# A change to a kernel

A Trainium2 kernel in raw Bass. Each change is traced through the code before it is run; then its result is given, and at the end why.

## The inputs

From the reference program:

~~~python
D_MODEL = 1024
BATCH = 1
SEQ = 1024
DEPTH = 1
HEAD_DIM = 64
A_Q_HEADS = 8
A_KV_HEADS = 2
A_WIDTH = A_Q_HEADS * HEAD_DIM
A_KV_WIDTH = A_KV_HEADS * HEAD_DIM
WINDOW = 128
BLOCK = 128
B_WIDTH = 256
B_BLOCKS = 4
B_BLOCK_DIM = B_WIDTH // B_BLOCKS
CONV_WIDTH = 4
LRU_C = 8.0
C_HEADS = 4
C_WIDTH = C_HEADS * HEAD_DIM
DECAY_RANK = 32
AICL_RANK = 32
VRES_RANK = 16
C_SHIFT_WIDTH = 3 * C_WIDTH + DECAY_RANK + AICL_RANK
GN_EPS = 64e-5
D_MIX = A_WIDTH + B_WIDTH + C_WIDTH
SPLIT_SIZES = (A_WIDTH, A_KV_WIDTH, A_KV_WIDTH, A_WIDTH,
               B_WIDTH, B_WIDTH,
               C_SHIFT_WIDTH, C_WIDTH)
D_IN = sum(SPLIT_SIZES)
LN_EPS = 1e-5
ALPHA = (2 * DEPTH) ** 0.25
BETA = (8 * DEPTH) ** -0.25
_first_inputs = first_inputs
_narrow_inputs = first_inputs
DEPTH_2 = 2
N_META = 16
N_A_LAYERS = DEPTH_2 // 2
N_B_LAYERS = DEPTH_2 - N_A_LAYERS
CONV_W = 3
N_HEADS = 8
QK_NOPE_DIM = 128
QK_ROPE_DIM = 64
V_DIM = 128
Q_RANK = 384
KV_RANK = 256
ROPE_THETA = 10000.0
def setup_inputs(seed=0):
    out = dict(first_inputs(seed))
    for name, value in second_inputs(seed + 1).items():
        if name != "x":
            out[name + "_2"] = value
    return out
def setup_inputs(seed=0):
    import zlib
    import numpy as np
    out = dict(_drawn_inputs(seed))
    spreads = {}
    factors = {'attn_sinks': 3.372,
     'meta_tokens_2': 3.008,
     'norm_mix_g_2': 4.156,
     'norm_ffn_g_2': 5.323,
     'kv_norm_g_2': 8.0,
     'ckv_norm_g_2': 25.189,
     'cq_norm_g_2': 8.0,
     'final_norm_g_2': 7.955}
    for name, (base, spread) in spreads.items():
        noise = np.random.default_rng([zlib.crc32(name.encode()), seed]).standard_normal(out[name].shape)
        drawn = base * np.exp(spread * noise) if base else spread * noise
        out[name] = __import__('jax').numpy.asarray(drawn.astype(out[name].dtype))
    for name, factor in factors.items():
        out[name] = (out[name] * factor).astype(out[name].dtype)
    return out
~~~

## The kernel

This version passes the check below. Parts that the changes do not touch are left out, as marked.

~~~python
import numpy as np
import concourse.bass as bass
from concourse import mybir
from contextlib import ExitStack
F32 = mybir.dt.float32
I32 = mybir.dt.int32
U32 = mybir.dt.uint32
ALU = mybir.AluOpType
ACT = mybir.ActivationFunctionType
AX = mybir.AxisListType
P = 128
HALF = 64
# ... lines 13 to 61 left out
    def sb(self, name, shape, dt=F32):
        return self.ctx.enter_context(self.nc.sbuf_tensor(f"{self.name}__{name}", shape, dt))
# ... lines 64 to 85 left out
class ChunkParts:
    def __init__(self, nc, ph):
        self.z = ph.sb("z", [P, TL, 2, HALF])
        self.masks = ph.sb("masks", [P, 4, HALF])
        self.lowm = ph.sb("lowm", [P, HALF])
        self.ident = ph.sb("ident", [P, P])
        self.idh = ph.sb("idh", [P, HALF])
def front(nc, D, proj, values, kkb, bb, dlt, wc, vec, win, ck):
    with Phase(nc, "fr") as ph:
# ... lines 95 to 102 left out
        w2a2 = ph.sb("w2a2", [HALF, TL * P])
        muwa = ph.sb("muwa", [HALF, 1])
# ... lines 105 to 112 left out
        lo = proj[0:HALF, WA_T]
# ... lines 114 to 125 left out
        with nc.Block() as block:
            @block.sync
            def _(sp):
# ... lines 129 to 132 left out
                for m in range(2, FRONT_TILES):
                    sp.wait_ge(done, m - 1)
                    sp.dma_start(wbuf[:, m % 2], in_tile(D, ORDER[m])).then_inc(w_loaded[m % 2], 16)
                    if m == FRONT_TILES - 1:
                        sp.wait_ge(evac, K_AT)
                        sp.wait_ge(cum_done, 1)
                        for h in range(2):
                            sp.dma_start(proj[HALF * h:HALF * h + HALF, KS_T],
                                         proj[HALF - HALF * h:P - HALF * h, K_T]).then_inc(turned_k, 16)
# ... lines 142 to 147 left out
            def _(pool):
# ... lines 149 to 154 left out
                for w, name in ((wa, "lru_wa"), (wx, "lru_wx")):
                    for n in range(4):
                        h = n % 2
                        pool.dma_start(w[HALF * h:HALF * h + HALF, n // 2, HALF * h:HALF * h + HALF],
# ... lines 159 to 172 left out
                for n in range(4):
                    select(ck.masks[:, n], ALU.is_ge if n % 2 == 0 else ALU.is_gt, -1, 1, 0.0, HALF)
                select(ck.lowm[:], ALU.is_ge, -1, 1, 1.0, HALF)
# ... lines 176 to 178 left out
                select(ck.idh[:], ALU.not_equal, 1, -1, 1.0, -HALF)
                for n in range(4):
                    select(ck.masks[0:HALF, n], ALU.is_ge if n % 2 == 0 else ALU.is_gt, -1, 1)
                select(ck.lowm[0:HALF], ALU.is_ge, -1, 1, 1.0)
# ... lines 183 to 292 left out
            def _(dve):
# ... lines 294 to 302 left out
                for h in range(2):
                    v.hold(V.memset(ones2[HALF * h:HALF * h + HALF, HALF * h:HALF * h + HALF], 1.0))
# ... lines 305 to 323 left out
                shift(lo, bb[0:HALF, 0], muwa[:, 0:1])
# ... lines 325 to 389 left out
def window_attention(nc, D, proj, values, bonus, vec, win, ck):
    with Phase(nc, "swa") as ph:
# ... lines 392 to 408 left out
        with nc.Block() as block:
# ... lines 410 to 417 left out
            def _(pe):
                mm = nc.tensor.matmul
                def scores(w):
# ... lines 421 to 423 left out
                    for a in range(2):
                        for h in range(2):
                            hp = slice(HALF * h, HALF * h + HALF)
# ... lines 427 to 439 left out
                def mix(w, a):
# ... lines 441 to 444 left out
                    for b in range(first_key(w) // P, 2):
                        for h in range(2):
                            last = mm(o_ps[HALF * h:HALF * h + HALF, a, 0:P], values[:, n - 1 + b, HALF * g:HALF * g + HALF],
# ... lines 448 to 474 left out
            def _(act):
                def exponentials(w, a):
                    if a == 0:
                        act.wait_ge(maxed, w + 1)
                    lo = first_key(w)
                    for h in range(2):
                        last = nc.scalar.activation(pr[:, w % 2, h, a, lo:], sc[:, w % 2, h, a, lo:], ACT.Exp,
                                                    bias=nm[:, w % 2, h, a:a + 1], accum_out=ls[:, w % 2, h, a:a + 1])
                    if a:
                        last.then_inc(exped, 1)
                def evacuate(w, a):
                    act.wait_ge(turned, 2 * w + a + 1)
                    if w:
                        act.wait_ge(mixed, 2 * (w - 1) + a + 1)
                    b = first_key(w) // P
                    nc.scalar.copy(pT[:, a, :, b:], t_ps[:, a].rearrange("p (h b q) -> p h b q", h=2, b=2)[:, :, b:]
                                   ).then_inc(turned_out, 1)
                def evacuate_fill(u):
                    act.wait_ge(filled, u + 1)
                    nc.scalar.copy(proj[:, LATE[u // 2], 512 * (u % 2):512 * (u % 2) + 512], f_ps[:, u % 2]
                                   ).then_inc(filled_out, 1)
                for a in range(2):
                    exponentials(0, a)
                for w in range(UNITS):
                    for a in range(2):
                        if w + 1 < UNITS:
                            exponentials(w + 1, a)
                        evacuate(w, a)
                    if w % 4 == 1:
                        evacuate_fill(w // 4)
                act.wait_ge(filled_out, FILLS // KT)
                nc.scalar.activation(proj[:, LATE[0]:LATE[-1] + 1], proj[:, LATE[0]:LATE[-1] + 1], ACT.Silu)
            @block.vector
            def _(dve):
                v = Chain(dve, v_own)
                V = nc.vector
                v(V.tensor_copy(sc[:, :, :, :, 2 * P], win.sinks[:].rearrange("p (g a h) -> p g h a", g=2, a=2)))
                def heads_of(b, slot):
                    return b[:, slot].rearrange("p h a k -> p (h a) k")
                def biggest(w):
                    lo, slot = first_key(w), w % 2
                    dve.wait_ge(scored, w + 1)
                    V.scalar_tensor_tensor(
                        out=heads_of(sc, slot)[:, :, lo:2 * P], in0=s_ps[:].rearrange("p h (a k) -> p (h a) k", a=2)[:, :, lo:],
                        scalar=HEAD_SCALE, in1=win.mask[:, lo:].unsqueeze(1).to_broadcast([P, 4, 2 * P - lo]),
                        op0=ALU.mult, op1=ALU.add).then_inc(taken, 1)
                    dve.wait_ge(taken, w + 1)
                    v(V.tensor_reduce(mx[:, slot].rearrange("p h a -> p (h a)"), heads_of(sc, slot)[:, :, lo:], AX.X, ALU.max))
                    V.tensor_scalar(nm[:, slot], mx[:, slot], -1.0, None, ALU.mult).then_inc(maxed, 1)
                def norm(w):
                    slot = w % 2
                    dve.wait_ge(exped, w + 1)
                    v(V.reciprocal(rd[:, slot], ls[:, slot]))
                    for a in range(2):
                        for h in range(2):
                            p = pr[:, slot, h, a, first_key(w):2 * P]
                            last = V.tensor_scalar(p, p, rd[:, slot, h, a:a + 1], None, ALU.mult)
                    last.then_inc(normed, 1)
                def gate(w, a):
                    dve.wait_ge(mixed, 2 * w + a + 1)
                    out = proj[:, G_T + 2 * (w % 2) + a, P * (w // 2):P * (w // 2) + P]
                    V.tensor_tensor(out, out, o_ps[:, a, 0:P], ALU.mult).then_inc(gated, 1)
                biggest(0)
                biggest(1)
                norm(0)
                for w in range(UNITS):
                    if w + 2 < UNITS:
                        biggest(w + 2)
                    if w + 1 < UNITS:
                        norm(w + 1)
                    for a in range(2):
                        gate(w, a)
                dve.wait_ge(gated, 2 * UNITS)
def chunks(nc, D, proj, kkb, bb, bonus, wc, vec, ck, next_loads):
    U = 4
    ROUNDS = NCH // 2
    features = [lambda t: proj[:, R_T + t], lambda t: kkb[:, t], lambda t: bb[:, t], lambda t: proj[:, CK_T + t],
                lambda t: proj[:, CV_T + t]]
    R, A, B, K, V_IN = range(5)
    MV, A_, V_, K_, B_, N1, LT, N2, MT = range(9)
    SQ = 5
# ... lines 556 to 563 stand in the diff
        st = ph.sb("st", [P, U, 6])
        mv = ph.sb("mv", [P, U, 2])
        rs = ph.sb("rs", [P, U])
        eps = ph.sb("eps", [P, 1])
        yraw = ph.sb("yraw", [P, U, HALF])
        yn = ph.sb("yn", [P, U, HALF])
        yo = ph.sb("yo", [P, TL, 2, CHUNK])
        X = [ph.ps(f"x{u}", [P, 512]) for u in range(U)]
        Y = [ph.ps(f"y{u}", [P, 512]) for u in range(U)]
        (v_own, crossed, masked, tok_out, inv_init, sq_done, pw_out, mv_done, mv_out, inv_done, inv_out, tav_done, tav_out,
         gr_done, gr_out, hz_out, zx_done, z_out, z_done, y_out, var_ready, rooted, y_in, y_turned, weighed) = (
             ph.sem(n) for n in (
                 "v_own", "crossed", "masked", "tok_out", "inv_init", "sq_done", "pw_out", "mv_done", "mv_out", "inv_done",
                 "inv_out", "tav_done", "tav_out", "gr_done", "gr_out", "hz_out", "zx_done", "z_out", "z_done", "y_out",
                 "var_ready", "rooted", "y_in", "y_turned", "weighed"))
        def tile_of(u):
            return u % 2
        def chunk_of(u):
            return u // 2
        def columns(i, u):
            return slice(CHUNK * (2 * i + chunk_of(u)), CHUNK * (2 * i + chunk_of(u)) + CHUNK)
        def feature(i, u, n):
            return features[n](tile_of(u))[:, columns(i, u)]
        def blocks(bank, first, count=1):
            return bank[:, HALF * first:HALF * (first + count)]
        with nc.Block() as block:
            @block.sync
            def _(sp):
                next_loads(sp)
            @block.gpsimd
            def _(pool):
                for i in range(ROUNDS):
                    for u in range(U):
                        pool.wait_ge(masked, i * U + u + 1)
                        nc.gpsimd.tensor_tensor(inv[:, u], big[:, u, LT], idh[:], ALU.add).then_inc(inv_init, 1)
            @block.vector
            def _(dve):
                v = Chain(dve, v_own)
                V = nc.vector
                v(V.memset(eps[:], GN_EPS))
                def statistics(i):
                    dve.wait_ge(y_out, i * U + U)
                    for u in range(U):
                        v.hold(V.bn_stats(st[:, u], yraw[:, u]))
                    v.wait()
                    for u in range(U):
                        v.hold(V.bn_aggr(mv[:, u], st[:, u]))
                    v.wait()
                    dve.sem_inc(var_ready, 1)
                def normalize(i):
                    dve.wait_ge(rooted, i + 1)
                    v(V.reciprocal(rs[:], rs[:]))
                    for u in range(U):
                        V.tensor_scalar(yn[:, u], yraw[:, u], mv[:, u, 0:1], rs[:, u:u + 1], ALU.subtract,
                                        ALU.mult).then_inc(y_in, 1)
                def weigh(i, u):
                    t = tile_of(u)
                    V.scalar_tensor_tensor(out=yo[:, t, chunk_of(u)], in0=blocks(X[u], 4), scalar=vec[:, t, 8:9],
                                           in1=bonus[:, t, columns(i, u)], op0=ALU.mult, op1=ALU.add).then_inc(weighed, 1)
                def finish(i):
                    dve.wait_ge(weighed, i * U + U)
                    out = proj[:, G_T + 6:G_T + 8, 2 * CHUNK * i:2 * CHUNK * (i + 1)]
                    v(V.tensor_tensor(out, out, yo[:].rearrange("p t c k -> p t (c k)"), ALU.mult))
                for i in range(ROUNDS):
                    for u in range(U):
                        dve.wait_ge(crossed, i * U + u + 1)
                        V.tensor_tensor(big[:, u, N1:MT + 1], blocks(X[u], 0, 4).rearrange("p (a b) -> p a b", a=4), masks[:],
                                        ALU.mult)
                        V.tensor_tensor(pw[:, u, 0], blocks(Y[u], 0), lowm[:], ALU.mult).then_inc(masked, 1)
                    for u in range(U):
                        dve.wait_ge(mv_done, i * U + u + 1)
                        V.tensor_copy(big[:, u, MV], blocks(Y[u], 0)).then_inc(mv_out, 1)
# ... lines 636 to 642 stand in the diff
                        dve.wait_ge(gr_done, i * U + u + 1)
                        V.tensor_tensor(gr[:, u, 0], blocks(Y[u], 0), idh[:], ALU.add)
                        V.tensor_tensor(gr[:, u, 1], blocks(Y[u], 1), feature(i, u, R), ALU.add).then_inc(gr_out, 1)
                    for c in range(2):
                        for u in (2 * c, 2 * c + 1):
                            t = tile_of(u)
                            dve.wait_ge(hz_out, i * U + u + 1)
                            dve.wait_ge(zx_done, i * U + u + 1)
                            V.scalar_tensor_tensor(out=z[:, t, 1 - c], in0=blocks(X[u], 3),
                                                   scalar=wc[:, t, 2 * i + c:2 * i + c + 1], in1=hz[:, u], op0=ALU.mult,
                                                   op1=ALU.add).then_inc(z_out, 1)
                        if i:
                            for u in (2 * c, 2 * c + 1):
                                weigh(i - 1, u)
                    if i:
                        finish(i - 1)
                    statistics(i)
                normalize(ROUNDS - 1)
                for u in range(U):
                    dve.wait_ge(y_turned, u + 1)
                    weigh(ROUNDS - 1, u)
                finish(ROUNDS - 1)
            @block.scalar
            def _(act):
                for i in range(ROUNDS):
                    for u in range(U):
                        act.wait_ge(masked, i * U + u + 1)
                        nc.scalar.copy(big[:, u, A_:B_ + 1].rearrange("p a b -> p (a b)"), blocks(Y[u], 1, 4)).then_inc(tok_out, 1)
# ... lines 671 to 677 stand in the diff
                    for u in range(U):
                        n = 2 * i + chunk_of(u)
                        act.wait_ge(gr_done, i * U + u + 1)
                        nc.scalar.activation(hz[:, u], blocks(X[u], 2), ACT.Copy,
                                             scale=wc[:, tile_of(u), n:n + 1]).then_inc(hz_out, 1)
                    for u in range(U):
                        act.wait_ge(z_done, i * U + u + 1)
                        nc.scalar.copy(yraw[:, u], blocks(Y[u], 3)).then_inc(y_out, 1)
                    act.wait_ge(var_ready, i + 1)
                    nc.scalar.activation(rs[:], mv[:, :, 1], ACT.Sqrt, bias=eps[:]).then_inc(rooted, 1)
            @block.tensor
            def _(pe):
                def both(out, weights, moving, start=True, stop=True):
                    for h in range(2):
                        hp = slice(HALF * h, HALF * h + HALF)
                        last = nc.tensor.matmul(out[hp], weights[hp], moving[hp], start=start, stop=stop)
                    return last
                def turn_output(i, u):
                    pe.wait_ge(y_in, i * U + u + 1)
                    return both(blocks(X[u], 4), yn[:, u], idh[:])
                for i in range(ROUNDS):
                    for u in range(U):
                        if i:
                            pe.wait_ge(z_out, (i - 1) * U + u + 1)
                            pe.wait_ge(y_out, (i - 1) * U + u + 1)
                        if i > 1:
                            pe.wait_ge(weighed, (i - 2) * U + u + 1)
                        r, a, b, k, val = (feature(i, u, n) for n in (R, A, B, K, V_IN))
                        for n, (rows, cols) in enumerate(((b, r), (b, a), (k, r), (k, a))):
                            both(blocks(X[u], n), rows, cols)
                        both(blocks(Y[u], 0), a, b)
                        for n, src in enumerate((a, val, k, b)):
                            last = both(blocks(Y[u], 1 + n), src, idh[:])
                        last.then_inc(crossed, 1)
                    for u in range(U):
                        pe.wait_ge(masked, i * U + u + 1)
                        both(blocks(X[u], 0), big[:, u, LT], pw[:, u, 0])
                        both(blocks(X[u], 1), pw[:, u, 0], big[:, u, LT]).then_inc(sq_done, 1)
                    for u in range(U):
                        pe.wait_ge(tok_out, i * U + u + 1)
                        both(blocks(Y[u], 0), big[:, u, MT], big[:, u, V_]).then_inc(mv_done, 1)
                    for n in range(SQ):
                        for u in range(U):
                            pe.wait_ge(pw_out, i * U * SQ + U * n + u + 1)
                            if n:
                                pe.wait_ge(inv_out, i * U * SQ + U * (n - 1) + u + 1)
# ... lines 724 to 733 stand in the diff
                             ).then_inc(tav_done, 1)
                    for u in range(U):
                        pe.wait_ge(tav_out, i * U + u + 1)
                        tmv = tav[:, u, 0]
                        both(blocks(X[u], 2), big[:, u, B_], tmv, stop=False)
                        both(blocks(X[u], 2), big[:, u, K_], big[:, u, V_], start=False)
                        both(blocks(Y[u], 0, 2), tav[:, u, 1], big[:, u, B_:N1 + 1].rearrange("p a b -> p (a b)"))
                        both(blocks(Y[u], 3), big[:, u, N1], tmv, stop=False)
                        both(blocks(Y[u], 3), big[:, u, N2], big[:, u, V_], start=False, stop=False).then_inc(gr_done, 1)
                    for c in range(2):
                        for u in (2 * c, 2 * c + 1):
                            t = tile_of(u)
                            pe.wait_ge(hz_out, i * U + u + 1)
                            pe.wait_ge(gr_out, i * U + u + 1)
                            if i:
                                turn_output(i - 1, u)
                            if c:
                                pe.wait_ge(z_out, i * U + t + 1)
                            elif i:
                                pe.wait_ge(z_out, (i - 1) * U + 2 + t + 1)
                            both(blocks(X[u], 3), gr[:, u, 0], z[:, t, c]).then_inc(zx_done, 1)
                        for u in (2 * c, 2 * c + 1):
                            t = tile_of(u)
                            both(blocks(Y[u], 3), gr[:, u, 1], z[:, t, c], start=False).then_inc(z_done, 1)
                for u in range(U):
                    pe.wait_ge(weighed, (ROUNDS - 2) * U + u + 1)
                    pe.wait_ge(z_out, (ROUNDS - 1) * U + u + 1)
                    turn_output(ROUNDS - 1, u).then_inc(y_turned, 1)
META = 16
T = META + SEQ
NORM_EPS = 1e-6
def make_identity(nc, pool, ident, sem):
    nc.gpsimd.memset(ident[:], 0.0).then_inc(sem, 1)
    pool.wait_ge(sem, 1)
    nc.gpsimd.affine_select(out=ident[:], in_=ident[:], compare_op=ALU.not_equal, fill=1.0,
                            base=0, pattern=[[-1, P]], channel_multiplier=1).then_inc(sem, 1)
class NormTurn:
    def __init__(self, nc, ph, outs, gains, spans, tile, made):
        self.nc, self.outs, self.gains, self.spans, self.tile, self.made = nc, outs, gains, spans, tile, made
        self.xh = ph.sb("xh", [P, 2, DM])
        self.sq = ph.sb("sq", [P, DM], mybir.dt.bfloat16)
        self.ss, self.rt, self.rs = (ph.sb(n, [P, 2]) for n in ("ss", "rt", "rs"))
        self.eps = ph.sb("neps", [P, 1])
        self.gain = ph.sb("gain", [P, len(gains), KT])
        self.ident = ph.sb("ident", [P, P])
        self.tp = ph.ps("tp", [P, 2, 2, 512])
        self.g_loaded, self.id_done, self.rooted, self.scaled, self.turned, self.out_done, self.own = (
            ph.sem(n) for n in ("g_loaded", "id_done", "nrooted", "scaled", "turned", "out_done", "n_own"))
    def load(self, sp):
        for n, g in enumerate(self.gains):
            sp.dma_start(self.gain[:, n], g).then_inc(self.g_loaded, 16)
    def constants(self, pool):
        make_identity(self.nc, pool, self.ident, self.id_done)
        self.nc.gpsimd.memset(self.eps[:], NORM_EPS).then_inc(self.id_done, 1)
    def square(self, act, n):
        r, b = self.spans[n][1], n % 2
        act.wait_ge(self.id_done, 3)
        act.wait_ge(self.made, n + 1)
        if n >= 2:
            act.wait_ge(self.scaled, n - 1)
        self.nc.scalar.activation(self.sq[0:r], self.tile(n), ACT.Square,
                                  accum_out=self.ss[0:r, b:b + 1]).then_inc(self.own, 1)
        act.wait_ge(self.own, n + 1)
        self.nc.scalar.activation(self.rt[0:r, b:b + 1], self.ss[0:r, b:b + 1], ACT.Sqrt, scale=1.0 / DM,
                                  bias=self.eps[0:r]).then_inc(self.rooted, 1)
    def scale(self, dve, v, n):
        r, b = self.spans[n][1], n % 2
        dve.wait_ge(self.rooted, n + 1)
        v(self.nc.vector.reciprocal(self.rs[0:r, b:b + 1], self.rt[0:r, b:b + 1]))
        if n >= 2:
            dve.wait_ge(self.turned, n - 1)
        self.nc.vector.tensor_scalar(self.xh[0:r, b], self.tile(n), self.rs[0:r, b:b + 1], None,
                                     ALU.mult).then_inc(self.scaled, 1)
    def turn(self, pe, n):
        r, b = self.spans[n][1], n % 2
        pe.wait_ge(self.scaled, n + 1)
        pe.wait_ge(self.id_done, 3)
        if n >= 2:
            pe.wait_ge(self.out_done, n - 1)
        for k in range(KT):
# ... lines 814 to 859 left out
        X = [2 * n for n in range(NP)]
        Y = [2 * n + 1 for n in range(NP)]
# ... lines 862 to 1108 left out
EXPERTS = GROUPS * PER_GROUP
# ... lines 1110 to 1112 left out
SPILL_BLOCKS = 2 * T // CAP
# ... lines 1114 to 1119 left out
ROPE = 64
# ... lines 1121 to 1126 left out
def back_and_route(nc, D, layer, tokens, src, h_in, h_out, keep, out, sums, tw, x_loaded, early, late, last):
# ... lines 1128 to 1132 left out
    X = [EXTRA + 2 * n for n in range(NP)]
    Y = [EXTRA + 2 * n + 1 for n in range(NP)]
# ... lines 1135 to 1144 left out
    with Phase(nc, "pb") as ph:
# ... lines 1146 to 1170 left out
        both = ph.sb("both", [P, 2, EXPERTS])
        before = ph.sb("before", [P, len(groups), 2, EXPERTS])
# ... lines 1173 to 1225 left out
        with nc.Block() as block:
# ... lines 1227 to 1296 left out
            def _(act):
# ... lines 1298 to 1310 left out
                def turned_out(j):
                    if j >= 2:
                        act.wait_ge(lg_done, 2 * (j - 1))
                    for c in halves_of(j):
                        act.wait_ge(turned, turn_count(j, c))
                        nc.scalar.copy(hnT[:, j % 2, HK * c:HK * c + HK].rearrange("p k q -> p (k q)"), tp[:, c]
# ... lines 1317 to 1320 left out
                if EXTRA:
                    act.wait_ge(extra_parts, 1)
                    nc.scalar.copy(parts, tp[:].rearrange("p a b -> p (a b)")).then_inc(extra_out, 1)
# ... lines 1324 to 1355 left out
            def _(pe):
# ... lines 1357 to 1425 left out
                def ranks(q):
# ... lines 1427 to 1435 left out
                    last = mm(rank_of[:, s], up[:], both[:, s], start=False, stop=(len(groups[q]) == 1))
                    if len(groups[q]) == 2:
                        last = mm(rank_of[:, 1], ones[:], both[:, 0], start=False, stop=True)
# ... lines 1439 to 1527 left out
                for i, counts in enumerate((before[:, LAST, 0], both[:, 0], both[:, 1])):
# ... lines 1529 to 1532 left out
            def _(dve):
# ... lines 1534 to 1585 left out
                def pick(q):
# ... lines 1587 to 1609 left out
                    v(tt(both[:, s], chosen[:, t, 0], chosen[:, t, 1], ALU.add))
                    dve.sem_inc(picked, 1)
                    if q < LAST:
                        counts = before[:, q]
                        for j in tiles:
                            v(tt(before[:, q + 1], counts, both[:, lane(j)].unsqueeze(1).to_broadcast([P, 2, EXPERTS]),
# ... lines 1616 to 1722 left out
def conv_mixer(nc, D, part, hnT, zT, w, w_loaded, next_loads):
    with Phase(nc, "cm") as ph:
# ... lines 1725 to 1748 left out
        bank = lambda u, x: acc[:, (7 * u + x) % 8, 0:TC]
        with nc.Block() as block:
# ... lines 1751 to 1796 left out
            def _(act):
                for u in range(2 * NU):
# ... lines 1799 to 1801 left out
                    nc.scalar.copy(e1[:, u % 2], bank(u, M1)).then_inc(e1_out, 1)
# ... lines 1803 to 1917 left out
def heads(nc, D, pre, arena, cq, ckv, kr, oT, next_loads):
    QT, CT = QR // P, KVR // P
    with Phase(nc, "hd") as ph:
# ... lines 1921 to 1980 left out
        with nc.Block() as block:
# ... lines 1982 to 2004 left out
            def _(pe):
# ... lines 2006 to 2034 left out
                def score(j, n):
# ... lines 2036 to 2042 left out
                    if i == NB - 1:
                        if j:
                            pe.wait_ge(oout, 2 * u)
                        for h in range(2):
                            half = slice(HALF * h, HALF * h + HALF)
# ... lines 2048 to 2053 left out
                    for c in range(len(pieces(i, 0))):
                        for h in range(2):
                            a, cols, bank = pieces(i, h)[c]
                            half = slice(HALF * h, HALF * h + HALF)
# ... lines 2058 to 2105 left out
            def _(act):
# ... lines 2107 to 2122 left out
                def evacuate(j, n, h):
# ... lines 2124 to 2126 left out
                    for g, group in enumerate(tiles_of(i)):
                        q = NQ * j + quads_before(n, h) + g
                        act.wait_ge(turned, q + 1)
                        last = nc.scalar.copy(pT[:, h, 4 * g:4 * g + len(group)].rearrange("p s q -> p (s q)"),
# ... lines 2131 to 2246 left out
def experts(nc, D, layer, tokens, keep, spill, gate, gu_slots, d_slots, xe, g_loaded, u_loaded, d_loaded, x_loaded, after, within):
    T, TT = tokens, -(-tokens // P)
    gate_in, up_in, down = expert_loads(nc, D, layer)
    with Phase(nc, "ex", within) as ph:
# ... lines 2251 to 2261 left out
        blocks = ph.sb("blocks", [P, SPILL_BLOCKS])
# ... lines 2263 to 2332 left out
        def xT_first(b):
            return nc.scalar.copy(xT[:, b, 0:4].rearrange("p k q -> p (k q)"), x_ps[:, 0])
# ... lines 2335 to 2340 left out
        def hT_copy(b):
            return nc.scalar.copy(hT[:, b].rearrange("p k q -> p (k q)"), ht_ps[:, b, 0:2 * P])
        def y_first(b):
            return nc.scalar.copy(ysb[:, b, 0:512], y_ps[:, 0])
# ... lines 2345 to 2355 left out
        def spill_plan(dve, v):
# ... lines 2357 to 2361 left out
            v(V.tensor_copy(blocks[:], blocks_i[:]))
# ... lines 2363 to 2367 left out
            v(tt(owner[:], send[0:1].unsqueeze(1).to_broadcast([1, SPILL_BLOCKS, EXPERTS]),
                 blocks[0:1].unsqueeze(2).to_broadcast([1, SPILL_BLOCKS, EXPERTS]), ALU.is_le))
# ... lines 2370 to 2373 left out
        def spill_slots(dve, v):
            V = nc.vector
            tt, ts, stt, red = V.tensor_tensor, V.tensor_scalar, V.scalar_tensor_tensor, V.tensor_reduce
            both = chosen[:].rearrange("p t c e -> p (t c) e")
            v(tt(both, both, begin[:].unsqueeze(1).to_broadcast([P, 2 * TT, EXPERTS]), ALU.mult))
            v(red(at_blk[:].rearrange("p t c -> p (t c)"), both, AX.X, ALU.add))
# ... lines 2380 to 2387 left out
            for n in range(2 * TT):
# ... lines 2389 to 2392 left out
                v(ts(hot_b[:, b], blocks[:], at_blk[:, t, c:c + 1], None, ALU.is_equal))
# ... lines 2394 to 2680 left out
def combine_and_latents(nc, D, gate, h_in, h_out, part, pre, cq, ckv, kr, next_loads):
    QT, CT, KW = QR // P, KVR // P, KVR + ROPE
    with Phase(nc, "cl") as ph:
# ... lines 2684 to 2718 left out
        with nc.Block() as block:
# ... lines 2720 to 2810 left out
            def _(act):
# ... lines 2812 to 2822 left out
                def turned_out(t):
# ... lines 2824 to 2826 left out
                    nc.scalar.copy(xT[:, t % 2].rearrange("p k q -> p (k q)"),
# ... lines 2828 to 2846 left out
                for t in range(TT):
# ... lines 2848 to 2851 left out
                    else:
                        act.wait_ge(parts_done, 1)
                        nc.scalar.copy(parts[:, 0:QR], aq[:, t % 2, 0:QR]).then_inc(parts_out, 1)
                        nc.scalar.copy(parts[:, QR:], ak[:, t % 2, 0:KW]).then_inc(parts_out, 1)
# ... lines 2856 to 3025 left out
def moe(nc, D, layer, tokens, src, out, h_out, gate, part, after, within=None):
# ... lines 3027 to 3054 left out
        last = [load(*a) for a in (("gu", 2, 1), ("d", 2, 0), ("d", 2, 1))]
# ... lines 3056 to 3108 left out
def lay_out(inputs):
# ... lines 3110 to 3116 left out
    tiles = np.concatenate([ga, gb, gc, q, k, xb, c, np.zeros((DM, HALF), w.dtype)], 1)
# ... lines 3118 to 3125 left out
    o["rwkv_mu_lo"] = np.ascontiguousarray(mu[768:].reshape(HALF, 1))
# ... lines 3127 to 3136 left out
    inv = np.float32(10000.0) ** (-np.arange(0, ROPE, 2, dtype=np.float32) / np.float32(ROPE))
    angle = np.arange(T, dtype=np.float32)[:, None] * inv[None, :]
# ... lines 3139 to 3163 left out
~~~

## The check

Each version is built for the chip and then run in the instruction-level simulator with its race detector on. The run must end, and the outputs must be finite and agree with the reference within bounds. A version can fail by a data race, a semaphore race, a deadlock, NaN or inf, wrong values, a read of memory that it has not written, or a refusal by the build. The simulator fills memory that was never written with NaN and refuses most reads of bytes that still belong to an earlier tile.

## Change 1, to the kernel above

~~~diff
--- before.py
+++ after.py
@@ -556,8 +556,8 @@
     with Phase(nc, "rwc") as ph:
         z, masks, lowm, idh = ck.z, ck.masks, ck.lowm, ck.idh
         big = ph.sb("big", [P, U, 9, HALF])
-        pw = ph.sb("pw", [P, U, 2, HALF])
-        inv = ph.sb("inv", [P, U, HALF])
+        powers = ph.sb("powers", [P, U, 3, HALF])
+        pw, inv = powers[:, :, 0:2], powers[:, :, 2]
         tav = ph.sb("tav", [P, U, 2, HALF])
         gr = ph.sb("gr", [P, U, 2, HALF])
         hz = ph.sb("hz", [P, U, HALF])
@@ -636,7 +636,7 @@
                     for n in range(SQ):
                         for u in range(U):
                             dve.wait_ge(inv_done, i * U * SQ + U * n + u + 1)
-                            V.tensor_tensor(inv[:, u], inv[:, u], blocks(Y[u], 0), ALU.add).then_inc(inv_out, 1)
+                            V.tensor_tensor(inv[:, u], inv[:, u], blocks(X[u], 2), ALU.add).then_inc(inv_out, 1)
                     if i:
                         normalize(i - 1)
                     for u in range(U):
@@ -671,7 +671,9 @@
                     for n in range(SQ):
                         for u in range(U):
                             act.wait_ge(sq_done, i * U * SQ + U * n + u + 1)
-                            nc.scalar.copy(pw[:, u].rearrange("p a b -> p (a b)"), blocks(X[u], 0, 2)).then_inc(pw_out, 1)
+                            kept = 2 if n < SQ - 1 else 1
+                            nc.scalar.copy(powers[:, u, 0:kept].rearrange("p a b -> p (a b)"), blocks(X[u], 0, kept)
+                                           ).then_inc(pw_out, 1)
                     for u in range(U):
                         act.wait_ge(tav_done, i * U + u + 1)
                         nc.scalar.copy(tav[:, u].rearrange("p a b -> p (a b)"), blocks(X[u], 0, 2)).then_inc(tav_out, 1)
@@ -724,10 +726,13 @@
                             else:
                                 pe.wait_ge(inv_init, i * U + u + 1)
                                 pe.wait_ge(mv_out, i * U + u + 1)
-                            both(blocks(Y[u], 0), pw[:, u, 0], inv[:, u]).then_inc(inv_done, 1)
+                            if n < SQ - 2:
+                                both(blocks(X[u], 1, 2), pw[:, u, 0], powers[:, u, 1:3].rearrange("p a b -> p (a b)")
+                                     ).then_inc(inv_done, 1)
+                            else:
+                                both(blocks(X[u], 2), pw[:, u, 0], inv[:, u]).then_inc(inv_done, 1)
                             if n < SQ - 1:
-                                both(blocks(X[u], 0), pw[:, u, 1], pw[:, u, 0])
-                                both(blocks(X[u], 1), pw[:, u, 0], pw[:, u, 1]).then_inc(sq_done, 1)
+                                both(blocks(X[u], 0), pw[:, u, 1], pw[:, u, 0]).then_inc(sq_done, 1)
                     for u in range(U):
                         pe.wait_ge(inv_out, i * U * SQ + U * (SQ - 1) + u + 1)
                         both(blocks(X[u], 0, 2), inv[:, u], big[:, u, MV:A_ + 1].rearrange("p a b -> p (a b)")
~~~

### Trace

1. Hunks in order.
 - Allocation: `pw` and `inv` become views of one SBUF tensor `powers [P, U, 3, HALF]`. Slots 0 and 1 are pw, slot 2 is inv. The byte total is the same.
 - DVE: the inverse update reads `blocks(X[u], 2)` instead of `blocks(Y[u], 0)`.
 - ACT: `kept` is 2 for n = 0..3 and 1 for n = 4. It copies X[u] blocks 0..kept-1 into `powers[:, u, 0:kept]`.
 - PE: for n = 0, 1, 2 one product `pw0.T @ [pw1, inv]` fills X[u] blocks 1 and 2 and raises `inv_done`. For n = 3, 4 the product goes to X[u] block 2. The square into X[u] block 0 follows for n < 4 and raises `sq_done`.

2. Shapes and views. `powers[:, u, 1:3]` is two adjacent 64-column slots, so `p a b -> p (a b)` gives 128 contiguous columns. `blocks(X[u], 1, 2)` is columns 64..191, also 128 wide, within one 512-column fp32 bank. `both` takes partitions 0..63 and 64..127 of each operand, as before. PE reads SBUF and writes PSUM; DVE has one PSUM input. All are legal.

3. First writers. pw1 is first used at PE n = 0, after `pe.wait_ge(pw_out, ...)`. ACT's n = 0 copy has kept = 2, from the two initial squares `both(blocks(X[u], 0), ...)` and `both(blocks(X[u], 1), ...)`. inv slot 2 is first written by Pool into `inv[:, u]`; PE waits `inv_init`. DVE's own first add waits `inv_done`, which follows that wait. `pw[:, u, 0]` is first written by DVE under the same name, with `masked`. Nothing is read before it is written.

4. Do the powers stay right? PE at n = 0 writes new pw1 to X1 and new pw0 to X0. ACT n = 1 copies both; PE n = 1 and n = 2 repeat, copied by ACT n = 2 and 3. PE n = 3 writes X0 only, and ACT n = 4 copies only block 0. PE n = 4 needs only pw0. The update `inv += pw0.T @ inv` keeps its operands, so the arithmetic is the old one.

5. Counts. Per u and round, `sq_done` rises once before the loop and four times inside, five in all, matching ACT's five waits. `inv_done` rises five times, matching DVE's five waits. For u = 0, i = 0, ACT waits for 1, 5, 9, 13, 17 and PE produces them in that order. No wait is starved.

6. Does a square clear the inverse product? The square at X0 has start=True. By the Trainium skill's PSUM page, `first_mm` clears written bits over the bank, not data. X1 and X2 are finished single products, so their values survive.

7. SBUF overlaps. After `inv_done`, DVE writes slot 2 while PE's square reads slots 0 and 1: disjoint. ACT overwrites slots 0 and 1 only after `sq_done`, raised by a matmul issued after every reader of the old slots; the TensorE page says matmuls complete in program order. PE n + 1 waits both `pw_out` and `inv_out`. These close.

8. PSUM bank sharing. X[u] is `ph.ps(f"x{u}", [P, 512])`, 2 KiB per partition: exactly one bank's worth, and every block of it lies in the same bank. At i = 0, u = 0, n = 0 PE issues the wide product, raising `inv_done` to 1, then at once `both(blocks(X[u], 0), pw[:, u, 1], pw[:, u, 0])`. DVE waits only `inv_done >= 1` and then reads `blocks(X[u], 2)`. Is the square ordered against that read? PE has no wait between the two products; the next `inv_out` wait for this u is at n = 1, after the square. DVE waits nothing from `sq_done`. So PE writes columns 0..63 while DVE may read columns 128..191, in the same bank and the same four quadrants.

9. Do disjoint columns excuse this? The PSUM page states that two engines on one bank × quadrant collide even at different columns, and that reads may return wrong data. Nothing closes it.

10. ACT against DVE. After `sq_done` reaches 1 + 4 = 5, ACT's n = 1 copy reads X[0] blocks 0 and 1. DVE's read of X[0] block 2 is tied only to `inv_done` 1. ACT does not wait `inv_out`. Two reads of one bank by different engines are unordered too, and the same page counts read against read as a collision.

11. Was this already so before? Previously the inverse product sat in Y[u], whose next PE write waited `inv_out`, while the squares sat in X[u]. So DVE on Y ran beside PE and ACT on X: different banks. Elsewhere the printed code keeps such accesses apart: ACT reads Y blocks 1..4 only after `masked`, which follows DVE's read of Y block 0; turn_output writes X block 4 only after `hz_out`, once ACT has read X block 2. The overlap is new.

12. A middle and a last trip. At n = 2 the pattern is identical. At n = 3 the product goes to X2 alone, and the square to X0 again follows without a wait. At n = 4 no square follows, and the later write of X0 and X1 for tav waits `inv_out`, so PE is ordered there. ACT's n = 4 copy precedes PE n = 4 through `pw_out`, so it is ordered against DVE's n = 4 add.

13. Weighing. Values, counts, views and byte-level ordering hold. The one fault is the shared bank X[u] in trips n = 0..3: PE's square, and ACT's copy after it, run unordered against DVE's read of block 2. It is met in the first round. The forecast is a race report of the PSUM bank kind; the remaining doubt is whether the detector judges PSUM by bank or by bytes.

Verdict before the run: it fails with a data race (chance of passing: 14 in 100).

### Result

The version failed with a data race.

~~~text
PsumBankConflict: PSUM bank conflict (core 0): DVE READ(rwc0__x0) and the earlier PE WRITE(rwc0__x0) both use PSUM bank 0, partitions 0-31, and nothing orders them: the earlier instruction is PE instruction #843 and engine DVE is only synchronized with PE instructions through #842.
Prior Instruction I-3530 :  PE Matmult out=[dt.float32@rwc0__x0_set:[[512, 64], [1, 64]]] in=[dt.float32@rwc0__powers_set:[[768, 64], [1, 64]], dt.float32@rwc0__powers_set+64:[[768, 64], [1, 64]]] start_tensor_calc=True stop_tensor_calc=True tile_size=(64, 64) tile_position=(0, 0) 
Current Instruction I-1962 : DVE TensorTensor wait:S[rwc0__inv_done]>=1 out=[dt.float32@rwc0__powers_set+128:[[768, 128], [1, 64]]] in=[dt.float32@rwc0__powers_set+128:[[768, 128], [1, 64]], dt.float32@rwc0__x0_set+128:[[512, 128], [1, 64]]] op=AluOpType.add  update:S[rwc0__inv_out]++1
~~~

## Trying a fix

Steps 8 and 10 found it: PE #843 is the square into `rwc0__x0` columns 0..63; DVE, waiting `inv_done` >= 1, knows only #842, half of the wide product, while reading from column 128. Repair: square before product, and ACT's copy after `inv_out`.

~~~diff
--- before.py
+++ after.py
@@ -672,4 +672,6 @@
                         for u in range(U):
                             act.wait_ge(sq_done, i * U * SQ + U * n + u + 1)
+                            if n:
+                                act.wait_ge(inv_out, i * U * SQ + U * (n - 1) + u + 1)
                             kept = 2 if n < SQ - 1 else 1
                             nc.scalar.copy(powers[:, u, 0:kept].rearrange("p a b -> p (a b)"), blocks(X[u], 0, kept)
@@ -727,4 +729,6 @@
                                 pe.wait_ge(inv_init, i * U + u + 1)
                                 pe.wait_ge(mv_out, i * U + u + 1)
+                            if n < SQ - 1:
+                                both(blocks(X[u], 0), pw[:, u, 1], pw[:, u, 0]).then_inc(sq_done, 1)
                             if n < SQ - 2:
                                 both(blocks(X[u], 1, 2), pw[:, u, 0], powers[:, u, 1:3].rearrange("p a b -> p (a b)")
@@ -732,6 +736,4 @@
                             else:
                                 both(blocks(X[u], 2), pw[:, u, 0], inv[:, u]).then_inc(inv_done, 1)
-                            if n < SQ - 1:
-                                both(blocks(X[u], 0), pw[:, u, 1], pw[:, u, 0]).then_inc(sq_done, 1)
                     for u in range(U):
                         pe.wait_ge(inv_out, i * U * SQ + U * (SQ - 1) + u + 1)
~~~

`inv_done` now follows every PE write of the trip, so DVE reads X[u] alone; ACT's later copy follows that read through `inv_out`, and PE's next trip waits for both. `inv_out` also covers the wide product's reads of slots 0 and 1. Counts stay five per u and round. ACT's wait for trip n - 1 forms no cycle. The remaining risk is a further bank conflict that this one hid. Chance of passing: 90 in 100.

The patched version passed the check.

The pass confirms that the reordered PE pair and ACT's wait together leave no report; neither of these two parts was tested alone, and no chip ran the patched version. The patch cures the fault and keeps `powers` and the wide product. It gives up two overlaps within a u: PE's square of trip n, up to n = 3, no longer runs beside DVE's add of that trip, and ACT's copy of trip n, from n = 1, no longer runs beside DVE's add of trip n - 1.

## Why change 1 failed

The Trainium skill's PSUM page gives the rule: two engines on one bank × quadrant need ordering, whatever the columns. Before the change DVE read `Y[u]` while the squares and ACT's copy used `X[u]`, so separate banks protected them.

A chip is exposed too: that page says an actual overlap raises `PSUM_COLLISION`, and that colliding reads mostly get wrong data. No chip run is shown.

The trace in hindsight. Step 8 decided it, and step 9 cited the rule that holds. The result settles step 13's doubt: the detector judges by bank and partitions, since the reported columns do not overlap.

The pair in step 10, ACT's copy against DVE's read, never had a report of its own; the patched version orders it with a wait on `inv_out`. Step 4's claim that the values hold could not be tested by the failing run. The patched version, with the same products and the square issued first, passed the comparison.

To carry over. When a change moves a matmul result into a PSUM bank that another product also uses, check that every two accesses by different engines to that bank and quadrant are ordered, by a wait or through a chain of waits, and not just those whose columns overlap.
